# A change to a kernel

A Trainium2 kernel in raw Bass. Each change is traced through the code before it is run; then its result is given, and at the end why.

## The inputs

From the reference program:

~~~python
D_MODEL = 1024
BATCH = 1
SEQ = 2048
DEPTH = 1
M_HEADS = 4
M_DH = D_MODEL // 8
M_W = M_HEADS * M_DH
M_CHUNK = 64
CONV_K = 4
F_HEADS = 8
F_DH = D_MODEL // 16
F_W = F_HEADS * F_DH
Q_BLOCK = 128
D_MIX = M_W + F_W
EPS = 1e-6
SPLITS = (M_W, M_W, M_W, M_W, M_W, M_HEADS, M_HEADS,
          F_W, F_W, F_W, F_W, F_HEADS)
SPLIT_IDX = [int(s) for s in np.cumsum(SPLITS)[:-1]]
D_IN = int(sum(SPLITS))
kernel_name = "hymba_mlstm_fox_adaln_layer"
_drawn_inputs = setup_inputs
def setup_inputs(seed: int = 0) -> dict:
    key = jax.random.key(seed)
    ks = jax.random.split(key, 16)
    f32 = jnp.float32
    x = jax.random.normal(ks[0], (BATCH, SEQ, D_MODEL), f32)
    c = jax.random.normal(ks[1], (BATCH, D_MODEL), f32)
    norm_g = 1.0 + 0.02 * jax.random.normal(ks[2], (DEPTH, D_MODEL), f32)
    w_ada = 0.5 * D_MODEL ** -0.5 * jax.random.normal(ks[3], (DEPTH, D_MODEL, 3 * D_MODEL), f32)
    b_ada = 0.02 * jax.random.normal(ks[4], (DEPTH, 3 * D_MODEL), f32)
    w_in = D_MODEL ** -0.5 * jax.random.normal(ks[5], (DEPTH, D_MODEL, D_IN), f32)
    conv_w = CONV_K ** -0.5 * jax.random.normal(ks[6], (DEPTH, CONV_K, 2 * M_W), f32)
    conv_b = 0.01 * jax.random.normal(ks[7], (DEPTH, 2 * M_W), f32)
    b_igate = 0.1 * jax.random.normal(ks[8], (DEPTH, M_HEADS), f32)
    b_fgate_m = (jnp.linspace(3.0, 6.0, M_HEADS, dtype=f32)[None, :]
                 + 0.1 * jax.random.normal(ks[9], (DEPTH, M_HEADS), f32))
    mlstm_norm_g = 1.0 + 0.02 * jax.random.normal(ks[10], (DEPTH, M_W), f32)
    b_fgate_f = (jnp.linspace(1.0, 5.0, F_HEADS, dtype=f32)[None, :]
                 + 0.1 * jax.random.normal(ks[11], (DEPTH, F_HEADS), f32))
    fox_qnorm_g = 1.0 + 0.02 * jax.random.normal(ks[12], (DEPTH, F_DH), f32)
    fox_knorm_g = 1.0 + 0.02 * jax.random.normal(ks[13], (DEPTH, F_DH), f32)
    w_out = D_MIX ** -0.5 * jax.random.normal(ks[14], (DEPTH, D_MIX, D_MODEL), f32)
    return {"x": x, "c": c, "norm_g": norm_g, "w_ada": w_ada, "b_ada": b_ada,
            "w_in": w_in, "conv_w": conv_w, "conv_b": conv_b, "b_igate": b_igate,
            "b_fgate_m": b_fgate_m, "mlstm_norm_g": mlstm_norm_g, "b_fgate_f": b_fgate_f,
            "fox_qnorm_g": fox_qnorm_g, "fox_knorm_g": fox_knorm_g, "w_out": w_out}
def setup_inputs(seed=0):
    import zlib
    import numpy as np
    out = dict(_drawn_inputs(seed))
    spreads = {}
    factors = {'norm_g': 6.396,
     'b_ada': 2.937,
     'conv_b': 64.0,
     'b_igate': 64.0,
     'mlstm_norm_g': 29.023,
     'fox_qnorm_g': 8.0,
     'fox_knorm_g': 8.0}
    for name, (base, spread) in spreads.items():
        noise = np.random.default_rng([zlib.crc32(name.encode()), seed]).standard_normal(out[name].shape)
        drawn = base * np.exp(spread * noise) if base else spread * noise
        out[name] = __import__('jax').numpy.asarray(drawn.astype(out[name].dtype))
    for name, factor in factors.items():
        out[name] = (out[name] * factor).astype(out[name].dtype)
    return out
~~~

## The kernel

This version passes the check below. Parts that the changes do not touch are left out, as marked.

~~~python
import math
from contextlib import ExitStack
import concourse.bass as bass
from concourse import mybir
F32 = mybir.dt.float32
F32R = mybir.dt.float32r
ALU = mybir.AluOpType
ACT = mybir.ActivationFunctionType
AX_X = mybir.AxisListType.X
P = 128
D_MODEL = 1024
SEQ = 2048
EPS = 1e-6
KT = D_MODEL // P
TT = SEQ // P
NB = 512
TB = SEQ // NB
M_HEADS, M_DH = 4, 128
F_HEADS, F_DH = 8, 64
M_W, F_W = M_HEADS * M_DH, F_HEADS * F_DH
CONV_K = 4
M_GATES = 5 * M_W
F_Q = M_GATES + 2 * M_HEADS
F_GATES = F_Q + 4 * F_W
D_IN = F_GATES + F_HEADS
M_TILES = 5 * M_W // P
F_TILES = 4 * F_W // P
U_TILES = M_TILES + F_TILES
HEADS_IN_TILE = P // F_DH
PARAM_ROWS = (CONV_K + 1) * 2 * M_HEADS + 2 + M_HEADS
CHUNK = 128
CHUNKS = SEQ // CHUNK
A_FV, A_MV, A_MO, A_MQ, A_MK, A_MZ, A_FZ = (i * M_HEADS for i in range(7))
COL_G, COL_WS, COL_EM, GATE_COLS = 0, 32, 64, 64 + M_HEADS
NORM_GAIN = (CONV_K + 1) * 2 * M_HEADS + 2
EXP_MAX = 88.0
MASKED = -1e30
ROW_I, ROW_F, ROW_FF = 0, 32, 64
def modulate_and_project(nc, a, scratch, keep):
    with ExitStack() as ctx:
        def sb(name, shape, dt=F32):
            return ctx.enter_context(nc.sbuf_tensor("a_" + name, shape, dt))
        def sem(name):
# ... lines 44 to 259 stand in the diff
            u_psum = sem("u_psum")
            half_free = sem("half_free")
            param_psum = sem("param_psum")
            gain_ready = sem("gain_ready")
            u_copied = sem("u_copied")
            squared = sem("squared")
# ... lines 266 to 268 left out
            mean_ready = sem("mean_ready")
            inverse_ready = sem("inverse_ready")
            root_ready = sem("root_ready")
            stage_hi = sem("stage_hi")
            sigmoid_ready = sem("sigmoid_ready")
            conv_started = sem("conv_started")
# ... lines 275 to 283 stand in the diff
            assert END == U_TILES and G % 2 == 0
# ... lines 285 to 317 stand in the diff
                    pool.wait_ge(finished, j + 4)
                    pool.dma_start(out, sb_view).then_inc(stored, 16)
                with pool.Fori(0, (TURN - NORM)) as n:
                    store(scratch["qkT"][:, bass.ds(n * P, P), :].rearrange("s p c -> p s c"), n + NORM, stage[:, :, :])
                with pool.Fori(0, END - TURN) as n:
                    store(scratch["arrays"][bass.ds(n * P, P), :], n + TURN, stage[:, 0, :])
# ... lines 324 to 339 stand in the diff
                    part = wg_land[:, :, first:first + count]
                    hi = wg_hi[:, :, row:row + count]
# ... lines 342 to 349 stand in the diff
                dve.tensor_copy(stage[0:ROW_FF + F_HEADS, 0, :],
                                ps_u[0:ROW_FF + F_HEADS, 1].rearrange("p b n -> p (b n)")).then_inc(half_free, 1)
                dve.wait_ge(half_free, 2)
                dve.sem_inc(finished, 1)
                def begin(par, n, j, split=True):
                    dve.wait_ge(u_psum, j + 2)
                    if split:
                        split_w(par, n + 1, j + 2)
# ... lines 358 to 360 left out
                with dve.Fori(0, (TURN - NORM) // 2) as n:
                    for par in range(2):
# ... lines 363 to 365 left out
                        dve.tensor_scalar(inv_rms[:, :], ps_u[:, par, 0, 0:TT * HEADS_IN_TILE], EPS, None,
                                          ALU.add).then_inc(mean_ready, 1)
                        dve.wait_ge(mean_ready, j + 1)
                        dve.reciprocal(inv_rms[:, :], inv_rms[:, :]).then_inc(inverse_ready, 1)
# ... lines 370 to 374 left out
                        dve.scalar_tensor_tensor(out=u_copy[:, par, :], in0=u_copy[:, par, :],
                                                 scalar=qk_gain[:, bass.ds(j, 1)], in1=flat(par),
                                                 op0=ALU.mult, op1=ALU.mult).then_inc(half_free, 1)
# ... lines 378 to 383 left out
                with dve.Fori(0, (CONV - TURN) // 2) as n:
                    for par in range(2):
# ... lines 386 to 391 left out
                        dve.sem_inc(half_free, 1)
                for kind, factor in ((0, 1.0), (1, float(M_DH) ** -0.5)):
                    with dve.Fori(0, G // 2) as n:
                        for par in range(2):
# ... lines 396 to 399 left out
                            for s in range(1, CONV_K):
                                dve.scalar_tensor_tensor(
                                    out=work[:, s:], in0=u_copy[:, par, 0:SEQ - s],
                                    scalar=params[:, bass.ds(i + (CONV_K - 1 - s) * 2 * G, 1)],
                                    in1=work[:, s:], op0=ALU.mult, op1=ALU.add).then_inc(tap_done, 1)
                                dve.wait_ge(tap_done, i * (CONV_K - 1) + s)
                                if s == 1:
                                    dve.sem_inc(half_free, 1)
                            dve.wait_ge(sigmoid_ready, i + 1)
                            dve.wait_ge(stored, (j + 1) * 16)
                            dve.scalar_tensor_tensor(out=stage[:, 0, :], in0=work[:, :], scalar=factor,
                                                     in1=stage[:, 1, :], op0=ALU.mult, op1=ALU.mult).then_inc(finished, 1)
                def silu(par, n, j, split):
# ... lines 413 to 417 left out
                    dve.sem_inc(half_free, 1)
                with dve.Fori(0, (END - SILU) // 2 - 1) as n:
# ... lines 420 to 423 left out
            @block.tensor
            def _(pe):
                def project(par, j, hi, lo, post=()):
                    for k in range(KT):
                        for b in range(TB):
                            cols = slice(b * NB, (b + 1) * NB)
                            pe.matmul(ps_u[:, par, b, :], hi[:, k, :], h_hi[:, k, cols], start=(k == 0), stop=False)
                            pe.matmul(ps_u[:, par, b, :], hi[:, k, :], h_lo[:, k, cols], start=False, stop=False)
                        for b in range(TB):
                            cols = slice(b * NB, (b + 1) * NB)
                            ins = pe.matmul(ps_u[:, par, b, :], lo[:, k, :], h_hi[:, k, cols],
                                            start=False, stop=(k == KT - 1))
                        for at, step in post:
                            if k == at:
# ... lines 438 to 444 stand in the diff
                    pe.wait_ge(squared, j + 1)
                    for t in range(TT):
                        ins = pe.matmul(ps_u[:, par, 0, t * HEADS_IN_TILE:(t + 1) * HEADS_IN_TILE],
                                        work[:, t * P:(t + 1) * P], head_mean[:, :], start=True, stop=True)
                    ins.then_inc(means_psum, 1)
                def turn(par, source):
                    view = ps_u[:, par].rearrange("p b (t n) -> p (b t) n", n=P)
                    for t in range(TT):
                        ins = pe.transpose(view[:, t, :], source[:, t * P:(t + 1) * P], ident[:, :])
                    ins.then_inc(post_psum, 1)
                def turned_norms(par, j):
                    pe.wait_ge(spread, j + 1)
                    turn(par, work)
# ... lines 458 to 465 stand in the diff
                project(1, 0, wg_hi[:, :, :], wg_lo[:, :, :])
                tile(0, 0)
                with pe.Fori(0, (TURN - NORM) // 2) as n:
                    tile(1, n * 2 + 1, ((2, head_means), (5, turned_norms)))
                    tile(0, n * 2 + 2, ((2, head_means), (5, turned_norms)))
                with pe.Fori(0, (CONV - TURN) // 2) as n:
                    tile(1, n * 2 + 1 + TURN, ((2, turned),))
                    tile(0, n * 2 + 2 + TURN, ((2, turned),))
                with pe.Fori(0, (END - CONV) // 2 - 1) as n:
# ... lines 475 to 477 left out
            @block.scalar
            def _(act):
                def copy(par, j, func=ACT.Copy):
# ... lines 481 to 487 left out
                act.activation(qk_gain[:, 0:G], params[:, 40:41].broadcast_to([P, G]), ACT.Copy,
                               scale=float(F_DH) ** -0.5)
                act.activation(qk_gain[:, G:2 * G], params[:, 41:42].broadcast_to([P, G]), ACT.Copy).then_inc(gain_ready, 1)
                with act.Fori(0, (TURN - NORM) // 2) as n:
                    for par in range(2):
# ... lines 493 to 497 left out
                        act.activation(inv_rms[:, :], inv_rms[:, :], ACT.Sqrt).then_inc(root_ready, 1)
# ... lines 499 to 502 left out
                with act.Fori(0, G // 2) as n:
                    for par in range(2):
                        copy(par, n * 2 + par + TURN + 2 * G, ACT.Sigmoid).then_inc(u_copied, 1)
                with act.Fori(0, G) as n:
                    for par in range(2):
# ... lines 508 to 510 left out
                        act.activation(work[:, :], flat(par), ACT.Identity,
                                       bias=params[:, bass.ds(i + CONV_K * 2 * G, 1)],
                                       scale=params[:, bass.ds(i + (CONV_K - 1) * 2 * G, 1)]).then_inc(conv_started, 1)
# ... lines 514 to 521 left out
def gate_rows(nc, a, scratch, keep):
    with ExitStack() as ctx:
        def sb(name, shape, dt=F32):
            return ctx.enter_context(nc.sbuf_tensor("g_" + name, shape, dt))
        def sem(name):
            return ctx.enter_context(nc.semaphore("g_" + name))
        R = ROW_FF + F_HEADS
        I, F, FF = slice(ROW_I, ROW_I + M_HEADS), slice(ROW_F, ROW_F + M_HEADS), slice(ROW_FF, ROW_FF + F_HEADS)
        LOGS = slice(0, R)
        pre = sb("pre", [R, SEQ])
        bias = sb("bias", [R, 1])
# ... lines 533 to 543 left out
        ident = sb("ident", [P, P])
        ps = ctx.enter_context(nc.psum_tensor("g_ps", [P, CHUNKS, P], F32))
        landed = sem("landed")
        zeroed = sem("zeroed")
        ident_ready = sem("ident_ready")
# ... lines 549 to 555 left out
        block = ctx.enter_context(nc.Block())
        @block.sync
        def _(sp):
            sp.dma_start(pre[:, :], scratch["gate_rows"]).then_inc(landed, 16)
            sp.wait_ge(step["bias_zero"], 1)
            for rows, name in ((I, "b_igate"), (F, "b_fgate_m"), (FF, "b_fgate_f")):
                sp.dma_start(bias[rows, :], a[name].rearrange("b h -> h b")).then_inc(landed, 16)
            sp.wait_ge(step["neg_sum_ready"], 1)
            sp.dma_start(scratch["f_negF"], neg_sum[FF, :]).then_inc(step["stored"], 16)
            sp.wait_ge(step["g_max_ready"], 1)
            sp.dma_start(scratch["m_G"], g_max[:, :]).then_inc(step["stored"], 16)
            sp.wait_ge(step["m_prev_ready"], 1)
            sp.dma_start(scratch["m_prev"], m_prev[:, :]).then_inc(step["stored"], 16)
            sp.wait_ge(step["exponentials"], 3)
            sp.dma_start(scratch["m_decay"], decay[:, :]).then_inc(step["stored"], 16)
            sp.wait_ge(step["stored"], 4 * 16)
        @block.gpsimd
        def _(pool):
            pool.memset(ident[:, :], 0.0).then_inc(zeroed, 1)
            pool.wait_ge(zeroed, 1)
            pool.affine_select(out=ident[:, :], in_=ident[:, :], compare_op=ALU.not_equal, fill=1.0, base=0,
                               pattern=[[-1, P]], channel_multiplier=1).then_inc(ident_ready, 1)
            pool.memset(columns[:, :], 0.0).then_inc(zeroed, 1)
            pool.memset(carried[:, :], 0.0).then_inc(zeroed, 1)
            pool.memset(keep_on[:, :], 1.0).then_inc(zeroed, 1)
            pool.wait_ge(zeroed, 4)
            pool.memset(chunked(keep_on[F, :])[:, :, 0:1], 0.0).then_inc(reset_ready, 1)
        @block.scalar
        def _(act):
            act.preload_act_table_set("natural_log_exp_and_others")
            act.wait_ge(step["biased"], 1)
            act.activation(log_f[LOGS, :], pre[LOGS, :], ACT.Abs).then_inc(step["magnitude"], 1)
            act.wait_ge(step["magnitude"], 1)
            act.activation(log_f[LOGS, :], log_f[LOGS, :], ACT.Exp, scale=-1.0).then_inc(step["exp_neg"], 1)
            act.wait_ge(step["exp_neg"], 1)
            act.activation(log_f[LOGS, :], log_f[LOGS, :], ACT.Ln, bias=1.0).then_inc(step["log1p"], 1)
            act.wait_ge(step["differences"], 3)
            act.activation(columns[COL_WS:COL_WS + M_HEADS, :], columns[COL_WS:COL_WS + M_HEADS, :],
                           ACT.Exp).then_inc(step["exponentials"], 1)
            act.activation(columns[COL_EM:COL_EM + M_HEADS, :], columns[COL_EM:COL_EM + M_HEADS, :],
                           ACT.Exp).then_inc(step["exponentials"], 1)
            act.activation(decay[:, :], decay[:, :], ACT.Exp).then_inc(step["exponentials"], 1)
        @block.vector
        def _(dve):
# ... lines 600 to 640 left out
        def _(pe):
            pe.wait_ge(ident_ready, 1)
            pe.wait_ge(step["exponentials"], 3)
            for c in range(CHUNKS):
                ins = pe.transpose(ps[:, c, 0:GATE_COLS], columns[:, c * CHUNK:(c + 1) * CHUNK],
                                   ident[0:GATE_COLS, 0:GATE_COLS])
            ins.then_inc(step["turned"], 1)
def forgetting_heads(nc, a, scratch, w_land):
    with ExitStack() as ctx:
        def sb(name, shape, dt=F32):
            return ctx.enter_context(nc.sbuf_tensor("f_" + name, shape, dt))
        def psum(name, shape):
            return ctx.enter_context(nc.psum_tensor("f_" + name, shape, F32))
        def sem(name):
            return ctx.enter_context(nc.semaphore("f_" + name))
# ... lines 656 to 674 left out
        ident = sb("ident", [P, P])
# ... lines 676 to 680 left out
        ps_t = psum("ps_t", [P, 2, 2, NB])
        ps_o = psum("ps_o", [P, NB])
        ps_x = psum("ps_x", [P, NB])
        zeroed = sem("zeroed")
        const_ready = sem("const_ready")
# ... lines 686 to 700 left out
        inv_ready = sem("inv_ready")
# ... lines 702 to 704 left out
        w_landed = sem("w_landed")
# ... lines 706 to 728 left out
        block = ctx.enter_context(nc.Block())
        @block.sync
        def _(sp):
# ... lines 732 to 777 left out
        def _(pool):
            pool.memset(ident[:, :], 0.0).then_inc(zeroed, 1)
            pool.memset(mask[:, :], 0.0).then_inc(zeroed, 1)
            pool.memset(fold[:, :], 0.0).then_inc(zeroed, 1)
            pool.wait_ge(zeroed, 3)
            pool.affine_select(out=ident[:, :], in_=ident[:, :], compare_op=ALU.not_equal, fill=1.0, base=0,
                               pattern=[[-1, P]], channel_multiplier=1).then_inc(const_ready, 1)
            pool.affine_select(out=mask[:, :], in_=mask[:, :], compare_op=ALU.is_ge, fill=MASKED, base=0,
                               pattern=[[-1, P]], channel_multiplier=1).then_inc(const_ready, 1)
            for h in range(2):
                pool.wait_ge(const_ready, 2 + h)
                pool.affine_select(out=fold[:, :], in_=fold[:, :], compare_op=ALU.not_equal, fill=1.0,
                                   base=-h * F_DH, pattern=[[-1, F_DH]], channel_multiplier=1).then_inc(const_ready, 1)
        @block.tensor
        def _(pe):
# ... lines 793 to 795 left out
            def pair_of_heads(n, last_pair):
# ... lines 797 to 810 left out
                def turn(g, p):
                    h, J = ORDER[g % LAST]
                    at = pairs_before(g, p)
                    for r in range(QT):
                        if p == 0:
                            pe.wait_ge(exp_ready, n * ALL_ROWS + g * QT + r + 1)
                        for e in range(2):
                            kt = 2 * p + e
                            if r * P >= columns_of(J, kt):
                                ins = pe.transpose(ps_t[:, at % 2, e, r * P:(r + 1) * P],
                                                   probs[:, g % 2, r, kt * P:(kt + 1) * P], ident[:, :])
                    ins.then_inc(t_psum, 1)
                def product(g, p):
# ... lines 824 to 832 left out
                    for e in range(2):
                        kt = 2 * p + e
                        first = columns_of(J, kt)
# ... lines 836 to 887 left out
        def _(dve):
# ... lines 889 to 893 left out
            def pair_of_heads(n, last_pair):
# ... lines 895 to 910 left out
                def odd(g, p):
                    h, J = ORDER[g % LAST]
                    at = pairs_before(g, p)
                    first = columns_of(J, 2 * p + 1)
# ... lines 915 to 960 left out
        def _(act):
# ... lines 962 to 1007 left out
def memory_heads_and_output(nc, a, scratch, keep, w_land, out):
    with ExitStack() as ctx:
        def sb(name, shape, dt=F32):
            return ctx.enter_context(nc.sbuf_tensor("m_" + name, shape, dt))
        def psum(name, shape):
            return ctx.enter_context(nc.psum_tensor("m_" + name, shape, F32))
        def sem(name):
            return ctx.enter_context(nc.semaphore("m_" + name))
        H, W = M_HEADS, M_DH + 1
# ... lines 1017 to 1024 left out
        w_in = sb("w_in", [P, 2, H, CHUNK])
# ... lines 1026 to 1036 left out
        rstd = sb("rstd", [P, H])
        normed = sb("normed", [P, H, M_DH])
        ident = sb("ident", [P, P])
# ... lines 1040 to 1042 left out
        gate = sb("gate", [P, D_MODEL])
# ... lines 1044 to 1047 left out
        update = sb("update", [P, 2, D_MODEL])
# ... lines 1049 to 1051 left out
        ps_m = psum("ps_m", [P, 3, NB])
# ... lines 1053 to 1059 left out
        zeroed = sem("zeroed")
        const_ready = sem("const_ready")
        state_zero = sem("state_zero")
        rows_landed = sem("rows_landed")
        landed = [sem(f"landed{i}") for i in range(2)]
        late_landed = [sem(f"late_landed{i}") for i in range(2)]
        x_landed = [sem(f"x_landed{i}") for i in range(2)]
# ... lines 1067 to 1078 left out
        inv_ready = sem("inv_ready")
# ... lines 1080 to 1085 left out
        rstd_ready = sem("rstd_ready")
# ... lines 1087 to 1097 left out
        LOADS, LATE_LOADS, ROW_LOADS = 5, 2, 3
        block = ctx.enter_context(nc.Block())
# ... lines 1100 to 1114 left out
            def load_x(par, c):
                sp.dma_start(x_in[:, par, :], a["x"][0, bass.ds(c * CHUNK, CHUNK), :]).then_inc(x_landed[par], 16)
# ... lines 1117 to 1203 left out
            def turn(c):
                pe.wait_ge(normed_ready, c + 1)
                for h in range(H):
                    ins = pe.transpose(ps_y[:, h, :], normed[:, h, :], ident[:, :])
                ins.then_inc(y_psum, 1)
# ... lines 1209 to 1350 left out
            def high(par, n, c):
                act.wait_ge(y_ready, c + 1)
                act.wait_ge(late_landed[par], (n + 1) * LATE_LOADS * 16)
                act.activation(y_hi[:, par], y[:, par], ACT.Copy).then_inc(yhi_ready, 1)
# ... lines 1355 to 1371 left out
def layer(nc, a, out):
    def dram(name, shape):
        return nc.dram_tensor("scratch_" + name, shape, F32).ap()
    scratch = {
        "gate": dram("gate", (P, D_MODEL)),
        "gate_rows": dram("gate_rows", (ROW_FF + F_HEADS, SEQ)),
        "qkT": dram("qkT", (2, 2 * F_W, SEQ)),
        "arrays": dram("arrays", (7 * M_W, SEQ)),
        "f_negF": dram("f_negF", (F_HEADS, SEQ)),
# ... lines 1381 to 1385 left out
    with ExitStack() as ctx:
        keep = {
            "params": ctx.enter_context(nc.sbuf_tensor("params", [P, PARAM_ROWS], F32)),
            "gate_cols": ctx.enter_context(nc.sbuf_tensor("gate_cols", [P, CHUNKS, GATE_COLS], F32)),
            "eps": ctx.enter_context(nc.sbuf_tensor("eps", [P, 1], F32)),
            "qk_gain": ctx.enter_context(nc.sbuf_tensor("qk_gain", [P, 2 * M_HEADS], F32)),
# ... lines 1392 to 1394 left out
        w_land = ctx.enter_context(nc.sbuf_tensor("w_land", [P, KT, D_MODEL], F32))
# ... lines 1396 to 1412 left out
~~~

## The check

Each version is built for the chip and then run in the instruction-level simulator with its race detector on. The run must end, and the outputs must be finite and agree with the reference within bounds. A version can fail by a data race, a semaphore race, a deadlock, NaN or inf, wrong values, a read of memory that it has not written, or a refusal by the build. The simulator fills memory that was never written with NaN and refuses most reads of bytes that still belong to an earlier tile. The race detector takes semaphore waits and drains, with what follows from them, as order. Queue order serves between TensorE's matmuls and transposes, except in the row-tile case below; on another engine it does not order a compute instruction's write after an earlier compute instruction's read, whatever the distance. It also counts as data races, when nothing orders them, two engines on one PSUM bank and 32-partition quadrant, reads included; two matmuls from different row tiles of one tiling mode into one bank and quadrant; and two Pool instructions in which different Q7 cores both read or both write the same 16 partitions, the cores being counted from each operand's start partition. A wait on an engine's compute instruction covers its earlier compute instructions. Most reads of SBUF or PSUM bytes last written under another tensor's name are refused, padding included.

## Change 1, to the kernel above

~~~diff
--- before.py
+++ after.py
@@ -44,216 +44,229 @@
             return ctx.enter_context(nc.semaphore("a_" + name))
         UN = 4
         WP = 256
-        AR = 4
+        AR = 3
         PIECES = 3 * D_MODEL // WP
-        COL_PIECES = 2 * D_MODEL // WP
-        assert PIECES % AR == 0 and COL_PIECES % AR == 0
-        H_SLOTS = 2
+        ROW_PIECES = 2 * D_MODEL // WP
+        HALF = NB // WP
+        T_SLOTS = 2
         params, qk_gain = keep["params"], keep["qk_gain"]
         h_hi = sb("h_hi", [P, KT, SEQ], F32R)
         h_lo = sb("h_lo", [P, KT, SEQ], F32R)
+        ident = sb("ident", [P, P])
+        head_mean = sb("head_mean", [P, HEADS_IN_TILE])
+        par_rows = sb("par_rows", [PARAM_ROWS, P])
+        w_land = sb("w_land", [P, 2, KT, P])
+        wg_land = sb("wg_land", [P, KT, 2 * M_HEADS + F_HEADS])
+        w_view = a["w_in"][0].rearrange("(k p) n -> p k n", p=P)
+        param_landed = sem("param_landed")
         with ExitStack() as early:
             def esb(name, shape, dt=F32):
                 return early.enter_context(nc.sbuf_tensor("a0_" + name, shape, dt))
             x_ring = esb("x_ring", [P, UN, D_MODEL])
             w_ring = esb("w_ring", [P, AR, KT, WP])
-            h_part = esb("h_part", [P, 2, KT, P])
-            vec_rows = esb("vec_rows", [4 * KT, P])
-            vec_cols = esb("vec_cols", [P, 4 * KT])
+            mod = esb("mod", [P, 3, D_MODEL])
+            gain = esb("gain", [P, D_MODEL])
+            c_rows = esb("c_rows", [KT, P])
+            c_cols = esb("c_cols", [P, KT])
             c_wide = esb("c_wide", [P, KT, P])
-            ident = esb("ident", [P, P])
-            mod_a = esb("mod_a", [P, KT])
-            mod_b = esb("mod_b", [P, KT])
-            scale1 = esb("scale1", [P, KT])
-            b_gate = esb("b_gate", [P, D_MODEL])
             sumsq = esb("sumsq", [P, TT])
-            meansq = esb("meansq", [P, TT])
-            inv_ms = esb("inv_ms", [P, TT])
+            rms = esb("rms", [P, TT])
             rstd = esb("rstd", [P, TT])
             junk = esb("junk", [P, D_MODEL])
-            ps_t = early.enter_context(nc.psum_tensor("a0_ps_t", [P, 2, KT, P], F32))
+            ps_t = early.enter_context(nc.psum_tensor("a0_ps_t", [P, T_SLOTS, KT, P], F32))
             ps_v = early.enter_context(nc.psum_tensor("a0_ps_v", [P, NB], F32))
-            ps_m = early.enter_context(nc.psum_tensor("a0_ps_m", [P, NB], F32))
-            ps_g = early.enter_context(nc.psum_tensor("a0_ps_g", [P, NB], F32))
-            vec_landed = sem("vec_landed")
-            bgate_landed = sem("bgate_landed")
+            ps_m = early.enter_context(nc.psum_tensor("a0_ps_m", [P, 2, NB], F32))
+            c_landed = sem("c_landed")
+            rows_landed = sem("rows_landed")
             x_landed = [sem(f"x_landed{u}") for u in range(UN)]
             w_landed = [sem(f"w_landed{u}") for u in range(AR)]
+            prefetched = sem("prefetched")
             w_used = sem("w_used")
             zeroed = sem("zeroed")
+            eps_ready = sem("eps_ready")
             ident_ready = sem("ident_ready")
-            vec_transposed = sem("vec_transposed")
-            vec_ready = sem("vec_ready")
-            cwide_ready = sem("cwide_ready")
-            scale1_done = sem("scale1_done")
+            c_transposed = sem("c_transposed")
+            c_ready = sem("c_ready")
+            c_wide_ready = sem("c_wide_ready")
             mod_ready = sem("mod_ready")
-            gate_psum = sem("gate_psum")
-            gate_taken = sem("gate_taken")
+            gain_done = sem("gain_done")
             gate_stored = sem("gate_stored")
             sumsq_ready = sem("sumsq_ready")
-            meansq_ready = sem("meansq_ready")
-            inv_ready = sem("inv_ready")
+            rms_ready = sem("rms_ready")
             rstd_ready = sem("rstd_ready")
             x_scaled = sem("x_scaled")
+            x_shifted = sem("x_shifted")
             xt_psum = sem("xt_psum")
-            xt_taken = sem("xt_taken")
-            hi_ready = sem("hi_ready")
+            h_hi_ready = sem("h_hi_ready")
             split_done = sem("split_done")
             block = early.enter_context(nc.Block())
             @block.sync
             def _(sp):
-                sp.dma_start(vec_rows[0:KT, :], a["c"].rearrange("b (k p) -> (b k) p", p=P)).then_inc(vec_landed, 16)
-                sp.dma_start(vec_rows[KT:2 * KT, :],
-                             a["norm_g"].rearrange("b (k p) -> (b k) p", p=P)).then_inc(vec_landed, 16)
-                sp.dma_start(vec_rows[2 * KT:4 * KT, :],
-                             a["b_ada"].rearrange("b (k p) -> (b k) p", p=P)[0:2 * KT, :]).then_inc(vec_landed, 16)
-                with sp.Fori(0, TT // UN) as n:
+                ada_view = a["w_ada"][0].rearrange("(k p) n -> p k n", p=P)
+                def load_piece(u, q):
+                    sp.dma_start(w_ring[:, u], ada_view[:, :, bass.ds(q * WP, WP)]).then_inc(w_landed[u], 16)
+                def load_x(u, t):
+                    sp.dma_start(x_ring[:, u, :], a["x"][0, bass.ds(t * P, P), :]).then_inc(x_landed[u], 16)
+                sp.dma_start(c_rows[:, :], a["c"].rearrange("b (k p) -> (b k) p", p=P)).then_inc(c_landed, 16)
+                for u in range(AR):
+                    load_piece(u, u)
+                sp.dma_start(mod[:, :, :].rearrange("p s d -> p (s d)"),
+                             a["b_ada"][0:1, :].broadcast_to([P, 3 * D_MODEL])).then_inc(rows_landed, 16)
+                sp.dma_start(gain[:, :], a["norm_g"][0:1, :].broadcast_to([P, D_MODEL])).then_inc(rows_landed, 16)
+                for u in range(2):
+                    load_x(u, u)
+                with sp.Fori(0, PIECES // AR - 1) as n:
+                    for u in range(AR):
+                        sp.wait_ge(w_used, n * AR + u + 1)
+                        load_piece(u, n * AR + u + AR)
+                for u in range(2, UN):
+                    load_x(u, u)
+                with sp.Fori(0, TT // UN - 1) as n:
                     for u in range(UN):
                         sp.wait_ge(xt_psum, n * UN + u + 1)
-                        sp.dma_start(x_ring[:, u, :],
-                                     a["x"][0, bass.ds((n * UN + u) * P, P), :]).then_inc(x_landed[u], 16)
-                sp.dma_start(b_gate[:, :],
-                             a["b_ada"][0:1, 2 * D_MODEL:3 * D_MODEL].broadcast_to([P, D_MODEL])).then_inc(bgate_landed, 16)
-                sp.wait_ge(gate_taken, PIECES - COL_PIECES)
-                sp.dma_start(scratch["gate"], b_gate[:, :]).then_inc(gate_stored, 16)
+                        load_x(u, n * UN + u + UN)
+                sp.dma_start(wg_land[:, :, 0:2 * M_HEADS], w_view[:, :, M_GATES:F_Q]).then_inc(prefetched, 16)
+                sp.dma_start(wg_land[:, :, 2 * M_HEADS:], w_view[:, :, F_GATES:D_IN]).then_inc(prefetched, 16)
+                for par in range(2):
+                    sp.dma_start(w_land[:, par], w_view[:, :, F_Q + par * P:F_Q + (par + 1) * P]).then_inc(prefetched, 16)
+                sp.wait_ge(mod_ready, 6)
+                sp.dma_start(scratch["gate"], mod[:, 2, :]).then_inc(gate_stored, 16)
                 sp.wait_ge(gate_stored, 16)
+                sp.wait_ge(prefetched, 64)
             @block.gpsimd
             def _(pool):
-                w_view = a["w_ada"][0].rearrange("(k p) n -> p k n", p=P)
                 pool.memset(ident[:, :], 0.0).then_inc(zeroed, 1)
-                pool.wait_ge(zeroed, 1)
+                pool.memset(head_mean[:, :], 0.0).then_inc(zeroed, 1)
+                pool.wait_ge(zeroed, 2)
                 pool.affine_select(out=ident[:, :], in_=ident[:, :], compare_op=ALU.not_equal, fill=1.0, base=0,
                                    pattern=[[-1, P]], channel_multiplier=1).then_inc(ident_ready, 1)
-                with pool.Fori(0, PIECES // AR) as n:
-                    for u in range(AR):
-                        pool.wait_ge(w_used, n * AR + u + 1)
-                        pool.dma_start(w_ring[:, u], w_view[:, :, bass.ds((n * AR + u) * WP, WP)]).then_inc(w_landed[u], 16)
+                for h in range(HEADS_IN_TILE):
+                    part = slice(h * F_DH, (h + 1) * F_DH)
+                    pool.wait_ge(ident_ready, h + 1)
+                    pool.memset(head_mean[part, h:h + 1], 1.0 / F_DH).then_inc(ident_ready, 1)
+                pool.dma_start(par_rows[0:32, :], a["conv_w"][0].rearrange("k (j p) -> (k j) p", p=P)).then_inc(param_landed, 16)
+                pool.dma_start(par_rows[32:40, :], a["conv_b"].rearrange("b (j p) -> (b j) p", p=P)).then_inc(param_landed, 16)
+                for h in range(HEADS_IN_TILE):
+                    part = slice(h * F_DH, (h + 1) * F_DH)
+                    pool.dma_start(par_rows[40:41, part], a["fox_qnorm_g"][:, :]).then_inc(param_landed, 16)
+                    pool.dma_start(par_rows[41:42, part], a["fox_knorm_g"][:, :]).then_inc(param_landed, 16)
+                pool.dma_start(par_rows[42:46, :],
+                               a["mlstm_norm_g"].rearrange("b (j p) -> (b j) p", p=P)).then_inc(param_landed, 16)
+                pool.wait_ge(mod_ready, 2)
+                with pool.Fori(0, TT // UN) as n:
+                    for u in range(UN):
+                        pool.wait_ge(x_scaled, n * UN + u + 1)
+                        pool.tensor_tensor(out=x_ring[:, u, :], in0=x_ring[:, u, :], in1=mod[:, 0, :], op=ALU.add
+                                           ).then_inc(x_shifted, 1)
+                pool.wait_ge(param_landed, 7 * 16)
             @block.scalar
             def _(act):
                 act.preload_act_table(ACT.Sqrt)
-                act.sem_inc(xt_taken, H_SLOTS)
-                def rms(n, u, t):
+                act.wait_ge(eps_ready, 1)
+                def root_mean_square(n, u, t):
                     act.wait_ge(x_landed[u], (n + 1) * 16)
                     act.activation(junk[:, :], x_ring[:, u, :], ACT.Square,
                                    accum_out=sumsq[:, bass.ds(t, 1)]).then_inc(sumsq_ready, 1)
-                    act.wait_ge(inv_ready, t + 1)
-                    act.activation(rstd[:, bass.ds(t, 1)], inv_ms[:, bass.ds(t, 1)], ACT.Sqrt).then_inc(rstd_ready, 1)
-                def modulated(u, t):
-                    act.wait_ge(xt_psum, t + 1 + UN)
-                    act.wait_ge(split_done, t + 1)
-                    for k in range(KT):
-                        ins = act.activation(h_part[:, u % 2, k, :], ps_t[:, u % 2, k, :], ACT.Identity,
-                                             bias=mod_b[:, k:k + 1], scale=mod_a[:, k:k + 1])
-                    ins.then_inc(xt_taken, 1)
-                rms(0, 0, 0)
-                act.wait_ge(mod_ready, 2)
+                    act.wait_ge(sumsq_ready, t + 1)
+                    act.activation(rms[:, bass.ds(t, 1)], sumsq[:, bass.ds(t, 1)], ACT.Sqrt,
+                                   bias=keep["eps"][:, 0:1], scale=1.0 / D_MODEL).then_inc(rms_ready, 1)
+                def high(u, t):
+                    act.wait_ge(xt_psum, t + 1)
+                    act.activation(h_hi[:, :, bass.ds(t * P, P)], ps_t[:, u % 2], ACT.Copy).then_inc(h_hi_ready, 1)
+                for t in range(2):
+                    root_mean_square(0, t, t)
                 with act.Fori(0, TT // UN - 1) as n:
                     for u in range(UN):
-                        rms(n + (u + 1) // UN, (u + 1) % UN, n * UN + u + 1)
-                        modulated(u, n * UN + u)
+                        root_mean_square(n + (u + 2) // UN, (u + 2) % UN, n * UN + u + 2)
+                        high(u, n * UN + u)
+                for u in range(UN):
+                    if u + 2 < UN:
+                        root_mean_square(TT // UN - 1, u + 2, TT - UN + u + 2)
+                    high(u, TT - UN + u)
+            @block.vector
+            def _(dve):
+                dve.memset(keep["eps"][:, :], EPS).then_inc(eps_ready, 1)
+                dve.sem_inc(split_done, T_SLOTS)
+                dve.wait_ge(c_transposed, 1)
+                dve.tensor_copy(c_cols[:, :], ps_v[:, 0:KT]).then_inc(c_ready, 1)
+                dve.wait_ge(c_ready, 1)
+                dve.tensor_copy(c_wide[:, :, :], c_cols[:, :].unsqueeze(2).broadcast_to([P, KT, P])
+                                ).then_inc(c_wide_ready, 1)
+                def add_bias(i):
+                    dve.wait_ge(w_used, (i + 1) * HALF)
+                    part = mod[:, i // 2, (i % 2) * NB:(i % 2 + 1) * NB]
+                    dve.tensor_add(part, ps_m[:, i % 2, :], part).then_inc(mod_ready, 1)
+                def scale(u, t):
+                    dve.wait_ge(rms_ready, t + 1)
+                    dve.reciprocal(rstd[:, bass.ds(t, 1)], rms[:, bass.ds(t, 1)]).then_inc(rstd_ready, 1)
+                    dve.wait_ge(rstd_ready, t + 1)
+                    dve.scalar_tensor_tensor(out=x_ring[:, u, :], in0=x_ring[:, u, :], scalar=rstd[:, bass.ds(t, 1)],
+                                             in1=gain[:, :], op0=ALU.mult, op1=ALU.mult).then_inc(x_scaled, 1)
+                def low(u, t):
+                    dve.wait_ge(h_hi_ready, t + 1)
+                    dve.tensor_sub(h_lo[:, :, bass.ds(t * P, P)], ps_t[:, u % 2],
+                                   h_hi[:, :, bass.ds(t * P, P)].bitcast(F32)).then_inc(split_done, 1)
+                dve.wait_ge(rows_landed, 32)
+                for i in range(4):
+                    add_bias(i)
+                dve.wait_ge(mod_ready, 4)
+                dve.scalar_tensor_tensor(out=gain[:, :], in0=mod[:, 1, :], scalar=1.0, in1=gain[:, :],
+                                         op0=ALU.add, op1=ALU.mult).then_inc(gain_done, 1)
+                dve.wait_ge(gain_done, 1)
+                scale(0, 0)
+                with dve.Fori(0, TT // UN - 1) as n:
+                    for u in range(UN):
+                        scale((u + 1) % UN, n * UN + u + 1)
+                        low(u, n * UN + u)
                 for u in range(UN):
                     if u + 1 < UN:
-                        rms(TT // UN - 1, u + 1, TT - UN + u + 1)
-                    modulated(u, TT - UN + u)
-            @block.vector
-            def _(dve):
-                dve.sem_inc(split_done, H_SLOTS)
-                dve.wait_ge(vec_transposed, 1)
-                dve.tensor_copy(vec_cols[:, :], ps_v[:, 0:4 * KT]).then_inc(vec_ready, 1)
-                dve.wait_ge(vec_ready, 1)
-                dve.tensor_copy(c_wide[:, :, :],
-                                vec_cols[:, 0:KT].unsqueeze(2).broadcast_to([P, KT, P])).then_inc(cwide_ready, 1)
-                def normalised(u, t):
-                    dve.wait_ge(sumsq_ready, t + 1)
-                    dve.tensor_scalar(meansq[:, bass.ds(t, 1)], sumsq[:, bass.ds(t, 1)], 1.0 / D_MODEL, EPS,
-                                      ALU.mult, ALU.add).then_inc(meansq_ready, 1)
-                    dve.wait_ge(meansq_ready, t + 1)
-                    dve.reciprocal(inv_ms[:, bass.ds(t, 1)], meansq[:, bass.ds(t, 1)]).then_inc(inv_ready, 1)
-                    dve.wait_ge(rstd_ready, t + 1)
-                    dve.tensor_scalar(x_ring[:, u, :], x_ring[:, u, :], rstd[:, bass.ds(t, 1)], None,
-                                      ALU.mult).then_inc(x_scaled, 1)
-                def split(u, t):
-                    dve.wait_ge(xt_taken, t + 1 + H_SLOTS)
-                    dve.tensor_copy(h_hi[:, :, bass.ds(t * P, P)], h_part[:, u % 2]).then_inc(hi_ready, 1)
-                    dve.wait_ge(hi_ready, t + 1)
-                    dve.tensor_sub(h_lo[:, :, bass.ds(t * P, P)], h_part[:, u % 2],
-                                   h_hi[:, :, bass.ds(t * P, P)].bitcast(F32)).then_inc(split_done, 1)
-                normalised(0, 0)
-                dve.wait_ge(w_used, AR + COL_PIECES)
-                dve.tensor_scalar(scale1[:, :], ps_m[:, KT:2 * KT], 1.0, None, ALU.add).then_inc(scale1_done, 1)
-                dve.wait_ge(scale1_done, 1)
-                dve.tensor_add(scale1[:, :], scale1[:, :], vec_cols[:, 3 * KT:4 * KT]).then_inc(scale1_done, 1)
-                dve.wait_ge(scale1_done, 2)
-                dve.tensor_mul(mod_a[:, :], scale1[:, :], vec_cols[:, KT:2 * KT]).then_inc(mod_ready, 1)
-                dve.tensor_add(mod_b[:, :], ps_m[:, 0:KT], vec_cols[:, 2 * KT:3 * KT]).then_inc(mod_ready, 1)
-                with dve.Fori(0, TT // UN - 1) as n:
-                    for u in range(UN):
-                        normalised((u + 1) % UN, n * UN + u + 1)
-                        split(u, n * UN + u)
-                for u in range(UN):
-                    if u + 1 < UN:
-                        normalised(u + 1, TT - UN + u + 1)
-                    split(u, TT - UN + u)
-                dve.wait_ge(bgate_landed, 16)
-                for q in range(PIECES - COL_PIECES):
-                    dve.wait_ge(gate_psum, q + 1)
-                    part = b_gate[:, q * WP:(q + 1) * WP]
-                    dve.tensor_add(part, ps_g[:, 0:WP], part).then_inc(gate_taken, 1)
+                        scale(u + 1, TT - UN + u + 1)
+                    low(u, TT - UN + u)
+                for i in range(4, 6):
+                    add_bias(i)
             @block.tensor
             def _(pe):
-                pe.sem_inc(xt_psum, UN)
-                pe.sem_inc(w_used, AR)
-                pe.wait_ge(vec_landed, 48)
+                pe.wait_ge(c_landed, 16)
                 pe.wait_ge(ident_ready, 1)
-                pe.transpose(ps_v[:, 0:4 * KT], vec_rows[:, :], ident[0:4 * KT, 0:4 * KT]).then_inc(vec_transposed, 1)
-                pe.wait_ge(vec_ready, 1)
-                for q in range(COL_PIECES):
-                    pe.wait_ge(w_landed[q % AR], (q // AR + 1) * 16)
-                    for j in range(WP // P):
-                        col = q * (WP // P) + j
-                        for k in range(KT):
-                            ins = pe.matmul(ps_m[:, col:col + 1], w_ring[:, q % AR, k, j * P:(j + 1) * P],
-                                            vec_cols[:, k:k + 1], start=(k == 0), stop=(k == KT - 1))
-                    ins.then_inc(w_used, 1)
-                with pe.Fori(0, TT // UN) as n:
+                pe.transpose(ps_v[:, 0:KT], c_rows[:, :], ident[0:KT, 0:KT]).then_inc(c_transposed, 1)
+                pe.wait_ge(c_wide_ready, 1)
+                def multiply(q, ks):
+                    if ks[0] == 0:
+                        pe.wait_ge(w_landed[q % AR], (q // AR + 1) * 16)
+                        if q % HALF == 0 and q >= 2 * HALF:
+                            pe.wait_ge(mod_ready, q // HALF - 1)
+                    for k in ks:
+                        ins = pe.matmul(ps_m[:, q // HALF % 2, q % HALF * WP:(q % HALF + 1) * WP], c_wide[:, k, :],
+                                        w_ring[:, q % AR, k, :], start=(k == 0), stop=(k == KT - 1))
+                    if ks[-1] == KT - 1:
+                        ins.then_inc(w_used, 1)
+                def turn(u, t):
+                    pe.wait_ge(x_shifted, t + 1)
+                    pe.wait_ge(split_done, t + 1)
+                    for k in range(KT):
+                        ins = pe.transpose(ps_t[:, u % 2, k, :], x_ring[:, u, k * P:(k + 1) * P], ident[:, :])
+                    ins.then_inc(xt_psum, 1)
+                for q in range(ROW_PIECES):
+                    multiply(q, range(KT))
+                for t in range(2 * (PIECES - ROW_PIECES)):
+                    multiply(ROW_PIECES + t // 2, range(t % 2 * KT // 2, (t % 2 + 1) * KT // 2))
+                    turn(t % UN, t)
+                with pe.Fori(2 * (PIECES - ROW_PIECES) // UN, TT // UN) as n:
                     for u in range(UN):
-                        t = n * UN + u
-                        pe.wait_ge(x_scaled, t + 1)
-                        pe.wait_ge(xt_taken, t + 1)
-                        for k in range(KT):
-                            ins = pe.transpose(ps_t[:, u % 2, k, :], x_ring[:, u, k * P:(k + 1) * P], ident[:, :])
-                        ins.then_inc(xt_psum, 1)
-                pe.wait_ge(cwide_ready, 1)
-                for q in range(COL_PIECES, PIECES):
-                    pe.wait_ge(w_landed[q % AR], (q // AR + 1) * 16)
-                    if q > COL_PIECES:
-                        pe.wait_ge(gate_taken, q - COL_PIECES)
-                    for k in range(KT):
-                        ins = pe.matmul(ps_g[:, 0:WP], c_wide[:, k, :], w_ring[:, q % AR, k, :],
-                                        start=(k == 0), stop=(k == KT - 1))
-                    ins.then_inc(gate_psum, 1)
+                        turn(u, n * UN + u)
         with ExitStack() as late:
             def lsb(name, shape, dt=F32):
                 return late.enter_context(nc.sbuf_tensor("a1_" + name, shape, dt))
-            w_land = lsb("w_land", [P, 2, KT, P])
             w_hi = lsb("w_hi", [P, 2, KT, P], F32R)
             w_lo = lsb("w_lo", [P, 2, KT, P], F32R)
-            wg_land = lsb("wg_land", [P, KT, 2 * M_HEADS + F_HEADS])
             wg_hi = lsb("wg_hi", [P, KT, P], F32R)
             wg_lo = lsb("wg_lo", [P, KT, P], F32R)
             u_copy = lsb("u_copy", [P, 2, SEQ])
             work = lsb("work", [P, SEQ])
             stage = lsb("stage", [P, 2, SEQ])
-            head_mean = lsb("head_mean", [P, HEADS_IN_TILE])
             inv_rms = lsb("inv_rms", [P, TT * HEADS_IN_TILE])
-            ident = lsb("ident", [P, P])
-            par_rows = lsb("par_rows", [PARAM_ROWS, P])
             ps_u = late.enter_context(nc.psum_tensor("a1_ps_u", [P, 2, TB, NB], F32))
             w_landed = [sem(f"wi_landed{u}") for u in range(2)]
-            wg_landed = sem("wg_landed")
-            param_landed = sem("param_landed")
-            const_zeroed = sem("const_zeroed")
-            const_ready = sem("const_ready")
             hi_ready = sem("w_hi_ready")
             w_split = sem("w_split")
             wg_split = sem("wg_split")
@@ -275,9 +288,8 @@
             tap_done = sem("tap_done")
             finished = sem("finished")
             stored = sem("stored")
-            w_view = a["w_in"][0].rearrange("(k p) n -> p k n", p=P)
             G = M_HEADS
-            LOADS = ((0, 3 * G, F_Q), (3 * G, 2 * G, 2 * M_W), (5 * G, 2 * G, 0), (7 * G, G, 4 * M_W),
+            LOADS = ((2, 3 * G - 2, F_Q + 2 * P), (3 * G, 2 * G, 2 * M_W), (5 * G, 2 * G, 0), (7 * G, G, 4 * M_W),
                      (8 * G, G, F_Q + 3 * F_W))
             NORM, TURN, CONV, SILU = 0, 2 * G, 5 * G, 7 * G
             END = 9 * G
@@ -285,33 +297,14 @@
             block = late.enter_context(nc.Block())
             @block.sync
             def _(sp):
-                sp.dma_start(wg_land[:, :, 0:2 * M_HEADS], w_view[:, :, M_GATES:F_Q]).then_inc(wg_landed, 16)
-                sp.dma_start(wg_land[:, :, 2 * M_HEADS:], w_view[:, :, F_GATES:D_IN]).then_inc(wg_landed, 16)
                 for first, count, column in LOADS:
                     with sp.Fori(0, count // 2) as n:
                         for par in range(2):
-                            sp.wait_ge(w_split, n * 2 + par + first + 1)
+                            sp.wait_ge(w_split, n * 2 + par + first - 1)
                             sp.dma_start(w_land[:, par],
                                          w_view[:, :, bass.ds((n * 2 + par) * P + column, P)]).then_inc(w_landed[par], 16)
             @block.gpsimd
             def _(pool):
-                pool.memset(ident[:, :], 0.0).then_inc(const_zeroed, 1)
-                pool.memset(head_mean[:, :], 0.0).then_inc(const_zeroed, 1)
-                pool.wait_ge(const_zeroed, 2)
-                pool.affine_select(out=ident[:, :], in_=ident[:, :], compare_op=ALU.not_equal, fill=1.0, base=0,
-                                   pattern=[[-1, P]], channel_multiplier=1).then_inc(const_ready, 1)
-                for h in range(HEADS_IN_TILE):
-                    part = slice(h * F_DH, (h + 1) * F_DH)
-                    pool.wait_ge(const_ready, h + 1)
-                    pool.memset(head_mean[part, h:h + 1], 1.0 / F_DH).then_inc(const_ready, 1)
-                pool.dma_start(par_rows[0:32, :], a["conv_w"][0].rearrange("k (j p) -> (k j) p", p=P)).then_inc(param_landed, 16)
-                pool.dma_start(par_rows[32:40, :], a["conv_b"].rearrange("b (j p) -> (b j) p", p=P)).then_inc(param_landed, 16)
-                for h in range(HEADS_IN_TILE):
-                    part = slice(h * F_DH, (h + 1) * F_DH)
-                    pool.dma_start(par_rows[40:41, part], a["fox_qnorm_g"][:, :]).then_inc(param_landed, 16)
-                    pool.dma_start(par_rows[41:42, part], a["fox_knorm_g"][:, :]).then_inc(param_landed, 16)
-                pool.dma_start(par_rows[42:46, :],
-                               a["mlstm_norm_g"].rearrange("b (j p) -> (b j) p", p=P)).then_inc(param_landed, 16)
                 pool.wait_ge(finished, 1 + 2)
                 pool.dma_start(scratch["gate_rows"], stage[0:ROW_FF + F_HEADS, 0, :]).then_inc(stored, 16)
                 def store(out, j, sb_view):
@@ -324,16 +317,15 @@
                 pool.wait_ge(stored, (END + 1) * 16)
             @block.vector
             def _(dve):
-                dve.sem_inc(w_split, 2)
                 dve.sem_inc(finished, 2)
                 def split_w(par, n, j):
-                    dve.wait_ge(w_landed[par], (n + 1) * 16)
+                    if n is not None:
+                        dve.wait_ge(w_landed[par], n * 16)
                     dve.tensor_copy(w_hi[:, par], w_land[:, par]).then_inc(hi_ready, 1)
                     dve.wait_ge(hi_ready, j + 1)
                     dve.tensor_sub(w_lo[:, par], w_land[:, par], w_hi[:, par].bitcast(F32)).then_inc(w_split, 1)
                 dve.memset(wg_hi[:, :, :].bitcast(F32), 0.0).then_inc(wg_split, 1)
                 dve.memset(wg_lo[:, :, :].bitcast(F32), 0.0).then_inc(wg_split, 1)
-                dve.wait_ge(wg_landed, 32)
                 dve.wait_ge(wg_split, 2)
                 for n, (row, first, count) in enumerate(((ROW_I, 0, M_HEADS), (ROW_F, M_HEADS, M_HEADS),
                                                          (ROW_FF, 2 * M_HEADS, F_HEADS))):
@@ -342,8 +334,8 @@
                     dve.tensor_copy(hi, part).then_inc(wg_split, 1)
                     dve.wait_ge(wg_split, 3 + 2 * n)
                     dve.tensor_sub(wg_lo[:, :, row:row + count], part, hi.bitcast(F32)).then_inc(wg_split, 1)
-                split_w(0, 0, 0)
-                split_w(1, 0, 1)
+                split_w(0, None, 0)
+                split_w(1, None, 1)
                 dve.wait_ge(param_psum, 1)
                 dve.tensor_copy(params[:, :], ps_u[:, 0, 0, 0:PARAM_ROWS]).then_inc(half_free, 1)
                 dve.wait_ge(u_psum, 1)
@@ -438,7 +430,7 @@
                                 step(1 - par, j - 1)
                     ins.then_inc(u_psum, 1)
                 def tile(par, j, post=()):
-                    pe.wait_ge(w_split, j + 3)
+                    pe.wait_ge(w_split, j + 1)
                     pe.wait_ge(half_free, j + 1)
                     project(par, j, w_hi[:, par], w_lo[:, par], post)
                 def head_means(par, j):
@@ -458,8 +450,6 @@
                 def turned(par, j):
                     pe.wait_ge(u_copied, j + 1)
                     turn(par, u_copy[:, par])
-                pe.wait_ge(const_ready, 3)
-                pe.wait_ge(param_landed, 7 * 16)
                 pe.transpose(ps_u[:, 0, 0, 0:PARAM_ROWS], par_rows[:, :],
                              ident[0:PARAM_ROWS, 0:PARAM_ROWS]).then_inc(param_psum, 1)
                 pe.wait_ge(wg_split, 8)
~~~

### Trace

1. Hunks.
- Hunk 1: `ident`, `head_mean`, `par_rows`, `w_land`, `wg_land`, `param_landed` move to the outer scope. The early block is rewritten: `AR = 3`; shift, scale and gate become rows `mod[P,3,1024]` through `ps_m[P,2,NB]`; Pool adds the shift into `x_ring`; `h_hi` comes from ACT and `h_lo` from DVE, both out of `ps_t`; new prefetches on `prefetched`; `keep["eps"]` is written here.
- Hunk 2: `LOADS[0]` becomes `(2, 10, F_Q + 2P)`.
- Hunk 3: the late SP wait drops by 2; the `wg_land` loads and the Pool constants leave.
- Hunks 4 and 5: `sem_inc(w_split, 2)` and the `wg_landed` wait go; `split_w` takes `None` and waits `n * 16`.
- Hunks 6 and 7: `tile` waits `j + 1`; PE loses the `const_ready` and `param_landed` waits.

2. SBUF, early scope, per partition. `h_hi` + `h_lo` 128 KiB; `ident` 0.5, `par_rows` 0.5, `w_land` 8, `wg_land` 0.5; `x_ring` 16, `w_ring` 24, `mod` 12, `gain` 4, `c_wide` 4, `junk` 4, `c_rows` 0.5, small tensors under 0.5. About 202.5 KiB plus `keep` (`gate_cols` 4352 B, `params` 184 B, small ones). In bytes: 131072 + 512 + 8 + 512 + 8192 + 512 + 16384 + 24576 + 12288 + 4096 + 512 + 32 + 4096 + 192 + 4096 = 207080; `keep` 4352 + 184 + 4 + 32 = 4572; total 211652. The Trainium skill, "SBUF — State Buffer", gives about 208 KiB usable, so about 1,200 B remain before padding. Lines 1392 to 1394 and 1396 to 1412 are left out. The late scope holds the same tensors as before. It fits on the printed lines.

3. PSUM. `ps_t` 2 × 4 KiB = 4 banks, `ps_v` 1, `ps_m` 2: 7 of 8.

4. `w_ring`. PIECES = 12, ROW_PIECES = 8, HALF = 2. Pieces 0..2 load at once. The loop (n = 0..2) waits `w_used >= 3n+u+1` before loading piece 3n+u+3 over piece 3n+u: first wait 1 for piece 3, last wait 9 for piece 11. PE waits `w_landed[q%3] >= (q//3+1)*16`; one DMA per semaphore is in flight, since the next waits for `w_used`. Closed.

5. Does SP's order block PE? SP must pass `w_used >= 9` before loading x tiles 2 and 3. PE order: q = 0..7, multiply(8, k0-3), turn 0, multiply(8, k4-7) gives `w_used` 9, turn 1. Turn 0 needs `x_shifted >= 1`: DVE `scale(0,0)` needs only x0, `rms_ready` 1 and `mod_ready` 4 (`w_used` 8); Pool needs `x_scaled` 1. Turn 1: DVE `scale(1)` needs `rms_ready` 2, from ACT's prologue. ACT's `root_mean_square(0, 2, 2)` needs x2, issued after `w_used` 9, which does not depend on ACT's `high(0)`. Turn 2 needs `split_done >= 3`: `low(0)` after `high(0)` after rms(2). x2 has landed, so this resolves. No cycle here.

6. The x ring, mid-run. ACT order: rms(t+2), high(t). rms(t+2) for t+2 ≥ 4 needs the load that waits `xt_psum >= t-1`, turn t−2, which needs `split_done >= t-1`, i.e. low(t−4), and scale(t−2). All earlier. Wait values: t = 4 is n = 0, u = 2: `n + 4//4 = 1`, slot 0, wait 32. t = 15: n = 3, slot 3, wait 64. The reload of slot u follows the transposes, which follow Pool's add, DVE's scale and, through `rms_ready`, ACT's Square read. Closed.

7. `ps_m` banks. Piece q writes bank `q//2 % 2`, columns `q%2 * 256`. `add_bias(i)` waits `w_used >= 2(i+1)` and reads bank i%2 while PE writes the other. q = 4 waits `mod_ready >= 1`, q = 6 waits 2, q = 8 waits 3 (add_bias(2), bank 0). q = 10 waits 4 (bank 1). add_bias(4), (5) wait 10 and 12; add_bias(4) reads bank 0 while PE has at most bank 1 open. Each piece's group ends before the next `start` in that bank; a `start` clears bits, not data, and the interleaved transposes go to `ps_t` banks. `N = 256` is within a bank.

8. `mod`. Written by DMA, `rows_landed >= 32` on DVE. Pool reads `mod[:,0]` after `mod_ready >= 2`. SP stores `mod[:,2]` after `mod_ready >= 6`. `gain` rewrite waits `mod_ready` 4, readers wait `gain_done`. Slots: i = 0,1 shift, 2,3 scale, 4,5 gate, matching the old `mod_b = ps_m[:,0:KT]`, scale next. Value: x·rstd·g(1+scale) + shift, with rstd = 1/sqrt(sumsq/D + eps). Same formula.

9. `ps_t` readers. ACT `high(t)` waits `xt_psum >= t+1`; DVE `low(t)` waits `h_hi_ready >= t+1`, so the two never share a bank. Turn t waits `split_done >= t+1`, preset 2, so low(t−2) on the same slot is complete. `u % 2 = t % 2` throughout. `low` has one PSUM input. `sem_inc(split_done, 2)` precedes DVE's engine increments, as before.

10. ACT's `junk`. The Square of t+1 rewrites `junk` after `act.wait_ge(sumsq_ready, t+1)`, which orders the write after write. `eps` is covered by `eps_ready`. Whether a later phase rewrites `keep["eps"]` lies in left-out lines; a block end lies between.

11. Pool. `head_mean` memsets wait `ident_ready` 1, 2; PE waits `ident_ready >= 1`, met first by `affine_select`. In the add loop each instruction works on all 128 partitions from partition 0, so each Q7 core keeps its own 16 partitions; repeated reads of `mod[:,0]` come from the same core. Different slots, each ordered by `x_scaled`. The memsets `head_mean[0:64]` and `[64:128]` start at different partitions but are separated by a wait. The last memset (from partition 64) and the first add are not ordered by a wait on `ident_ready` 3: counted from operand starts, cores 0..3 write partitions 64..127 of `head_mean`, while the add has cores 4..7 write those partitions of `x_ring`. Is the memset finished? The add waits `mod_ready` 2, which follows from `ident_ready >= 1` only. Under the stated rule, two Pool instructions with different cores writing the same 16 partitions count as a race. The bytes differ by tensor, and the rule as worded speaks of partitions; this remains a possible finding, not a certain one.

12. Operand legality. ACT writes `h_hi` as F32R; line 1354 does the same for `y_hi`, whose dtype is left out. The Trainium skill does not say that ScalarE may not write float32r. A residual risk.

13. Late block. `w_split` now counts real splits. Load of tile j waits `j − 1`: split of j−2 done, as before (j+1 with preset 2). `tile(j)` waits j+1: split j. `begin` calls `split_w(par, n+1, ...)`; the old wait (n+2)·16 included the first load, the new wait (n+1)·16 excludes it. Consistent. Tile 2 loads column F_Q + 2P; count 10 ends at tile 11. The removed waits are replaced by `prefetched >= 64` and `param_landed >= 112` at the ends of the early queues, with the block end between; `params` copy still waits `param_psum`. The moved tensors keep one name across both blocks.

14. Weighing. No certain fault. Counts, banks and slots close. Open items: the unordered Pool pair of step 11, the F32R write, the margin of about 1,200 B. The riskiest new access is DVE and ACT both reading `ps_t`, closed by `dve.wait_ge(h_hi_ready, t + 1)`. The forecast is a pass, with a data race the next most likely result.

Verdict before the run: it passes the check (chance of passing: 62 in 100).

### Result

The version failed with a data race.

~~~text
RaceCondition: Serialization hazard (Pool instruction with Q7 core 0 writing SBUF partitions 64-79 then Pool instruction with Q7 core 4 writing SBUF partitions 64-79): the earlier instruction is Pool instruction #10 and engine Pool is only synchronized with Pool instructions through #9 when the current instruction issues; two Q7 cores both reading, or both writing, the same 16 SBUF partitions at the same time can corrupt data and hang the Pool engine (seen on trn2 hardware). Make the Pool engine wait for the earlier instruction's completion before it issues the current one.
Earlier instruction:
I-173 :  PL Memset wait:S[a_ident_ready]>=2 out=[dt.float32@a_head_mean_set+129:[[2, 64], [1, 1]]] mode=Const constant=1015021568  update:S[a_ident_ready]++1
Current instruction:
I-192 :  PL TensorTensor wait:S[a_x_scaled]>=R[Pool_tmp_189] out=[dt.float32@a0_x_ring_set:[[4096, 128], [1, 1024]]] in=[dt.float32@a0_x_ring_set:[[4096, 128], [1, 1024]], dt.float32@a0_mod_set:[[3072, 128], [1, 1024]]] op=AluOpType.add  update:S[a_x_shifted]++1
~~~

## Trying a fix

Step 11 found it: I-173, Pool #10, is the `head_mean` memset from partition 64, core 0 writing 64-79; I-192 is the add, core 4 writing them. The memset makes `ident_ready` 3, which only Pool can await; synchronization reaches #9. One wait before the loop serves all adds.

~~~diff
--- before.py
+++ after.py
@@ -153,4 +153,5 @@
                 pool.dma_start(par_rows[42:46, :],
                                a["mlstm_norm_g"].rearrange("b (j p) -> (b j) p", p=P)).then_inc(param_landed, 16)
+                pool.wait_ge(ident_ready, 1 + HEADS_IN_TILE)
                 pool.wait_ge(mod_ready, 2)
                 with pool.Fori(0, TT // UN) as n:
~~~

`ident_ready` gets 1 from `affine_select` and 1 from each of two memsets, so `1 + HEADS_IN_TILE` is 3 and covers Pool #10 before any add. All three increments precede the wait on Pool and depend on no later work, so no deadlock follows, and no space is added. Later adds span the same 128 partitions. What remains is a fault that this stop hid, such as the F32R write or the late-block counts; a pass is likelier. Chance of passing: 80 in 100.

The patched version passed the check.

The run confirms that waiting for `ident_ready` 3 cures the fault; it was not run on a chip. The wait stands after the parameter DMAs, so it gives up only an overlap of the last memset with the first add. The cause's "which only Pool can await" is false: any engine can wait on a semaphore, as PE did with `pe.wait_ge(const_ready, 3)`. No other printed Pool pair needs mending.

## Why change 1 failed

The check's rule decides: different Q7 cores, counted from each operand's start partition, may not both write the same 16 partitions without a wait or a drain between them, whatever the tensors. Before the change the `head_mean` memsets stood in the late block, where only DMAs followed the last of them on Pool. The Trainium skill, "GPSIMD Engine Reference", says that consecutive Pool instructions are no barrier between cores. The hazard is real on trn2.

The trace in hindsight. Step 11 had the pair, the core counts and the missing wait, then discounted them: "The bytes differ by tensor, and the rule as worded speaks of partitions; this remains a possible finding, not a certain one." The rule has no byte condition, so with no wait for value 3 the finding was certain. Step 14's "No certain fault" was therefore false, and the forecast should have been a data race. Its "riskiest new access" was wrong too: that was the Pool pair, and the patched version passed with the same reads of `ps_t`.

Two smaller slips did not decide the result. Step 9 says that `sem_inc(split_done, 2)` precedes DVE's engine increments; that holds for the increments of `split_done`, but the memset that raises `eps_ready` stands before it. Step 12 says that line 1354 does the same for `y_hi`, which is unsupported, because the dtype of `y_hi` is not printed.

The recounts hold for step 2 (207080 + 4572 = 211652) and for steps 4, 7 and, on the printed lines, 13. The other open items, ScalarE writing `h_hi` as F32R and the SBUF margin, stand unchanged in the patched version, so neither fails the check.

To carry over. When a change brings together two Pool compute instructions whose operands start at different partitions, count the Q7 cores from each start. If different cores both read, or both write, the same 16 partitions, the later instruction needs a wait or a drain before it that covers the earlier one's completion. The check compares partitions and cores, so using different tensors does not exempt the pair.
